# A change to a kernel

A Trainium2 kernel in raw Bass. Each change is traced through the code before it is run; then its result is given, and at the end why.

## The inputs

From the reference program:

~~~python
D_MODEL = 1024
BATCH = 1
SEQ = 512
DEPTH = 1
MEM_LEN = 256
HG_HEADS = 4
HG_KEY_DIM = 128
HG_VAL_DIM = 128
HG_KW = HG_HEADS * HG_KEY_DIM
HG_VW = HG_HEADS * HG_VAL_DIM
HG_CHUNK = 64
ATT_Q_HEADS = 8
ATT_KV_HEADS = 2
ATT_GROUP = ATT_Q_HEADS // ATT_KV_HEADS
ATT_HEAD_DIM = 64
ATT_QW = ATT_Q_HEADS * ATT_HEAD_DIM
ATT_KVW = ATT_KV_HEADS * ATT_HEAD_DIM
WINDOW = 128
ATT_BLOCK = 128
ROPE_THETA = 500000.0
ROT_DIM = ATT_HEAD_DIM // 4
MEM_HEADS = 4
MEM_HEAD_DIM = D_MODEL // MEM_HEADS
D_FF = 2816
CONV_WIDTH = 3
NORM_EPS = 1e-6
IN_SPLITS = (HG_KW, HG_KW, HG_KW, HG_VW, HG_VW, ATT_QW, ATT_KVW, ATT_KVW, D_MODEL, D_MODEL)
IN_COLS = sum(IN_SPLITS)
SPLIT_IDX = [int(c) for c in np.cumsum(IN_SPLITS)[:-1]]
CHUNK = 64
Q_BLOCK = 128
EPS = 1e-6
MLA_HEADS = 8
MLA_NOPE = 64
MLA_ROPE = 32
MLA_V = 64
MLA_Q_RANK = 384
MLA_KV_RANK = 256
ROPE_BASE = 10000.0
MLA_WIDTH = MLA_HEADS * MLA_V
DSA_HEADS = 8
DSA_HEAD_DIM = 64
DSA_WIDTH = DSA_HEADS * DSA_HEAD_DIM
def setup_inputs(seed=0):
    out = dict(first_inputs(seed))
    for name, value in second_inputs(seed + 1).items():
        if name != "x":
            out[name + "_2"] = value
    return out
def setup_inputs(seed=0):
    import zlib
    import numpy as np
    out = dict(_drawn_inputs(seed))
    spreads = {}
    factors = {'norm_mix': 4.625,
     'lower_bounds': 3.299,
     'hg_norm': 6.87,
     'attn_sink': 8.0,
     'norm_mem': 8.0,
     'norm_mem_kv': 8.0,
     'norm_ffn': 3.68,
     'conv_b': 8.0,
     'final_norm': 2.766,
     'norm_g_2': 4.432,
     'g_q_lat_2': 8.0,
     'g_kv_lat_2': 8.0}
    for name, (base, spread) in spreads.items():
        noise = np.random.default_rng([zlib.crc32(name.encode()), seed]).standard_normal(out[name].shape)
        drawn = base * np.exp(spread * noise) if base else spread * noise
        out[name] = __import__('jax').numpy.asarray(drawn.astype(out[name].dtype))
    for name, factor in factors.items():
        out[name] = (out[name] * factor).astype(out[name].dtype)
    return out
~~~

## The kernel

This version passes the check below. Parts that the changes do not touch are left out, as marked.

~~~python
from contextlib import ExitStack
import numpy as np
import concourse.bass as bass
from concourse import mybir
F32, F32R, I32 = mybir.dt.float32, mybir.dt.float32r, mybir.dt.int32
ACT = mybir.ActivationFunctionType
ALU = mybir.AluOpType
AX = mybir.AxisListType
P = 128
S = 512
ST = S // P
D = 1024
DC = D // P
MEM = 256
EPS = 1e-6
# ... lines 16 to 18 left out
HG_HEADS = 4
# ... lines 20 to 22 left out
LQ = LEVELS * HALF
# ... lines 24 to 40 left out
BLK = 8
# ... lines 42 to 49 left out
RAW_AT, TURN_AT = [0, 1, 3, 5], [2, 4, 6, 7]
MIX = [1, 1, 1, 0] * (DC // 2)
# ... lines 52 to 59 stand in the diff
    ("q_idx", [1] * 2), ("w_idx", [1]), ("k_idx", [1]), ("w_turn", [0]), ("q_lat", [1] * 3), ("c_kv", [1] * 2),
    ("k_rope", [1]), ("z_a", [1] * 4), ("uq", [1, 0] * 3), ("ukv_k", [1, 0] * 2), ("ukv_v", [1, 0, 0, 0] * 2),
# ... lines 62 to 64 left out
FIRST, ENDS = {}, []
_slots = 0
for _name, _need in STREAM:
    FIRST[_name] = len(ENDS)
# ... lines 69 to 72 left out
def running(table):
    at, n = {}, 0
    for name, count in table:
        at[name] = n
        n += count
    return at, n
SPLIT, _ = running([("mix", DC), ("rec", 4), ("att", 4), ("merged", DC), ("memory", DC), ("mem", DC),
                    ("mem_out", DC), ("ffn", DC), ("hidden", FC), ("mix2", DC), ("q_lat", 3),
                    ("c_kv", 2), ("y_a", 4), ("y_b", 4), ("merged2", DC)])
NORMS = ["mix", "memory", "mem", "ffn", "final", "mix2", "q_lat", "c_kv", "out"]
CHUNKS = {n: {"q_lat": 3, "c_kv": 2}.get(n, DC) for n in NORMS}
SQUARE, _ = running([(n, CHUNKS[n]) for n in NORMS])
ADDED, _ = running([(n, CHUNKS[n] - 1) for n in NORMS])
# ... lines 86 to 91 stand in the diff
def causal(i):
    return 0, i + 1
# ... lines 94 to 123 left out
AT_R, COLS_R = running(CONST_R)
AT_A, COLS_A = running(CONST_A)
AT_D, COLS_D = running(CONST_D)
def build(nc, stream, xT, memT, pos, vecs, ident_d, const_r, const_a, const_d, sink_d, relb_d, gvec, x1_d, outT):
    with ExitStack() as ctx:
        def sem(name):
            return ctx.enter_context(nc.semaphore(name))
        top = [1152]
        def place(name, shape, dt=F32, at=None):
            size = 4 * int(np.prod(shape[1:]))
            off = -(-top[0] // 32) * 32 if at is None else at
            assert off + size <= 229344, (name, off + size)
            if at is None:
                top[0] = off + size
            return nc.alloc_sbuf_tensor_at(name, shape, dt, offset=off)
        hT0 = top[0]
        hT = place("hT", [P, DC, S])
        nH = place("nH", [P, DC, S], F32R)
        nL = place("nL", [P, DC, S], F32R)
        ring = place("ring", [P, RAW, BLK * P])
        wH = place("wH", [P, SPL, BLK * P], F32R)
        wL = place("wL", [P, SPL, BLK * P], F32R)
# ... lines 146 to 152 stand in the diff
        nt = place("nt", [P, 2, S])
        sgb = place("sgb", [P, 2, S])
# ... lines 155 to 157 left out
        sinks = place("sinks", [P, 8])
        tick = place("tick", [P, 2])
# ... lines 160 to 172 stand in the diff
        gla0 = top[0]
        lf = place("lf", [P, 2, S])
        lftH = place("lftH", [P, 2, ST, P], F32R)
        lftL = place("lftL", [P, 2, ST, P], F32R)
        landing = place("landing", [P, COLS_R], at=top[0])
        E = place("E", [P, 2, 4, S])
        X = place("X", [P, 2, 2, LEVELS * P])
# ... lines 180 to 182 left out
        top[0] = gla0
        recH = place("recH", [P, 4, S], F32R)
        recL = place("recL", [P, 4, S], F32R)
        attH = place("attH", [P, 4, S], F32R)
        attL = place("attL", [P, 4, S], F32R)
# ... lines 188 to 196 stand in the diff
        mgL = place("mgL", [P, DC, S], F32R, at=wx0)
        top[0] = OVER
        memx = place("memx", [P, DC, MEM])
# ... lines 200 to 211 left out
        top[0] = OVER
        aH = place("aH", [P, FC, S], F32R)
        aL = place("aL", [P, FC, S], F32R)
# ... lines 215 to 220 stand in the diff
        wtok = place("wtok", [P, ST, IDX_HEADS])
        gv = place("gv", [8, TOEP])
# ... lines 223 to 231 left out
        top[0] = late0
        qlat = place("qlat", [P, 3, S])
# ... lines 234 to 240 left out
        top[0] = d0
# ... lines 242 to 246 left out
        za = place("za", [P, 4, S])
# ... lines 248 to 251 left out
        top[0] = b0
# ... lines 253 to 256 left out
        top[0] = d0
# ... lines 258 to 260 left out
        mtD = place("mtD", [P, DC, S])
        sgD = place("sgD", [P, 2, S])
# ... lines 263 to 267 left out
        def bank(b):
            return pair[b // 2][:, S * (b % 2):S * (b % 2) + S]
        def vcol(name, c):
            i = VEC[name] + c
            return vec[:, i:i + 1]
# ... lines 273 to 278 left out
        landed = [sem(f"landed{i}") for i in range(RAW)]
        high_done = sem("high_done")
        split_done = sem("split_done")
# ... lines 282 to 292 stand in the diff
            sem(n) for n in ("sq_made", "sq_added", "sum_done", "std_made", "r_made"))
        v_turned = sem("v_turned")
        nt_made, nh_made, nl_made = sem("nt_made"), sem("nh_made"), sem("nl_made")
        sg_made = sem("sg_made")
        x1_made, y_made = sem("x1_made"), sem("y_made")
        rot_done, rot_used, rotated = sem("rot_done"), sem("rot_used"), sem("rotated")
        f_made, lf_made, lf_turned, lh_made, lft_made, zero_one = (
            sem(n) for n in ("f_made", "lf_made", "lf_turned", "lh_made", "lft_made", "zero_one"))
# ... lines 301 to 306 left out
        a_sc, a_max, a_neg, a_exp, a_prob, a_turn, a_pt, a_pv = (
            sem("a_" + n) for n in ("sc", "max", "neg", "exp", "prob", "turn", "pt", "pv"))
        t_sc, t_relu, t_acc = sem("t_sc"), sem("t_relu"), sem("t_acc")
        gv_done, gv_out = sem("gv_done"), sem("gv_out")
        def out_of_bank(eng, g):
            eng.wait_ge(freed[g % 2], g // 2 + 1)
        block = ctx.enter_context(nc.Block())
# ... lines 314 to 320 stand in the diff
            with sp.Fori(0, SLOTS // RAW - 1) as n:
                for r in range(RAW):
                    sp.wait_ge(split_done, RAW * n + r + 1)
                    sp.dma_start(ring[:, r, :], slots[n + 1, r]).then_inc(landed[r], 16)
        @block.gpsimd
        def _(pool):
            pool.memset(ones[:, :], 1.0).then_inc(ones_set, 1)
# ... lines 328 to 344 left out
        def _(pe):
            mm = nc.tensor.matmul
            n_slot, n_phase = [0], [0]
            def barrier():
                n_phase[0] += 1
                pe.drain().then_inc(phase, 1)
                pe.wait_ge(phase, 3 * n_phase[0])
            def norm_sum(name, width=S):
                pe.wait_ge(sq_added, ADDED[name] + CHUNKS[name] - 1)
                if NORMS.index(name):
                    pe.wait_ge(std_made, NORMS.index(name))
                mm(bank(7)[:, :width], ones[:, :], sums[:, :width], start=True, stop=True).then_inc(sum_done, 1)
# ... lines 357 to 373 left out
            def project(stage, c0, n, xs, width=S, inputs=None):
                for c in range(c0, c0 + n):
                    out = open_bank(FIRST[stage] + c)[:, :width]
                    for k, x in enumerate(xs):
# ... lines 378 to 381 left out
                        last = three(out, weight(r, k % BLK), x, k == 0, k == len(xs) - 1)
                        if k % BLK == BLK - 1 or k == len(xs) - 1:
                            last.then_inc(multiplied, 1)
            def turn_chunk(stage, raw, at, k, tiles=ST):
                out_of_bank(pe, FIRST[stage] + raw)
                out = open_bank(FIRST[stage] + at)
                for t in range(tiles):
                    cs = slice(P * t, P * t + P)
                    last = nc.tensor.transpose(out[:, cs], vraw[:, k % 2, cs], ident[:, :])
                last.then_inc(v_turned, 1)
# ... lines 392 to 397 left out
            def halves(stage, first, n_slots, k_n, xs, then=None):
                for s in range(n_slots):
                    g = FIRST[stage] + first(s)
                    r = open_slot()
                    for half in range(2):
# ... lines 403 to 408 stand in the diff
            def rotate(name, n, src, raw, perm):
                m = ROTATE[name] + n
                out_of_bank(pe, raw)
                if m >= 2:
                    pe.wait_ge(rot_used, m - 1)
                mm(bank(2 + m % 2), perm, src, start=True, stop=True).then_inc(rot_done, 1)
            def head_step(h, j):
                if j < 4:
                    project(f"head{h}", j, 1, n_parts, inputs="mix" if h + j == 0 else None)
                else:
                    turn_chunk(f"head{h}", 3, 4, TURNED[f"head{h}"])
            def recurrence(beside):
# ... lines 421 to 466 left out
                def cross_scores(h):
# ... lines 468 to 473 left out
                    for j in range(ST):
# ... lines 475 to 478 left out
                        last = mm(out[:, far], E[:, b, 3, cs], E[:, b, 2, far], start=True, stop=True)
                    last.then_inc(cross_done, 1)
                def output(h):
                    pe.wait_ge(cross_out, h + 1)
                    pe.wait_ge(s_made, ST * (h + 1))
                    pe.wait_ge(exp_done, UNITS * (h + 1) + (2 if h + 1 < HG_HEADS else 0))
                    for j in range(ST):
# ... lines 486 to 493 stand in the diff
                    cross_scores(h)
# ... lines 495 to 563 left out
            def mix_step(stage, k, branch):
# ... lines 565 to 567 left out
                half = k % 4 - 2
# ... lines 569 to 572 left out
                for i in range(4):
                    last = three(out, weight(r, 4 * half + i), branch[i], i == 0, i == 3)
# ... lines 575 to 578 left out
            n_parts = parts(nH, nL, DC)
            pe.wait_ge(ones_set, 2)
            norm_sum("mix")
            pe.wait_ge(ld_a, 48)
            for j in range(5):
# ... lines 584 to 598 stand in the diff
            rotate("first", 4, ka[:, :], FIRST["k_a"], c_a("perm", 0, P))
# ... lines 600 to 603 left out
            def window_value(h, t, bk):
                rows = slice(64 * (h // 4), 64 * (h // 4) + 64)
                return va[:, t, rows], rows
            rec, att = parts(recH, recL, 4), parts(attH, attL, 4)
            def rec_beside(x):
# ... lines 609 to 619 stand in the diff
                stage, k0 = f"mem{h}", TURNED[f"mem{h}"]
# ... lines 621 to 644 left out
            attention("memory", mem_terms, mem_value, mx, mPT, mem_beside)
            project("mem_o", 0, DC, parts(moH, moL, DC), inputs="mem_out")
            norm_sum("ffn")
            barrier()
# ... lines 649 to 655 stand in the diff
            turn_chunk("w_idx", 0, FIRST["w_turn"] - FIRST["w_idx"], TURNED["w_idx"])
            pe.wait_ge(ld_d, 32)
            rows = slice(0, REL_BUCKETS)
            mm(bank(4)[0:8, :], relb[:, :], c_d("onehot", 0, S)[rows, :], start=True, stop=True)
# ... lines 660 to 671 stand in the diff
                    pe.wait_ge(t_relu, n - 1)
                mm(bank(2 + n % 2)[:, :P * (i + 1)], qi[:, h // 4, P * i:P * i + P], kiz[:, h % 4, :P * (i + 1)],
# ... lines 674 to 691 left out
            def dsa_products(x):
# ... lines 693 to 695 left out
                elif stage is not None:
                    project(stage, j, 1, n_parts)
# ... lines 698 to 710 stand in the diff
        @block.scalar
        def _(act):
            A = nc.scalar.activation
            n_phase = [0]
            def barrier():
                n_phase[0] += 1
                act.drain().then_inc(phase, 1)
# ... lines 718 to 724 stand in the diff
                A(dst, b if cols is None else cols(b), ACT.Copy, scale=scale).then_inc(free, 1)
            def squares(name, x, ready, width=S):
                for c in range(CHUNKS[name]):
                    a = ADDED[name] + c - 1
                    ready(c)
                    if c and a >= 2:
                        act.wait_ge(sq_added, a - 1)
                    A(sq[:, a % 2, :width] if c else sums[:, :width], x[:, c, :], ACT.Square).then_inc(sq_made, 1)
            def deviation(name, width=S):
                i = NORMS.index(name)
                act.wait_ge(sum_done, i + 1)
                if i:
                    act.wait_ge(r_made, i)
                A(std[:, :width], bank(7)[:, :width], ACT.Sqrt, scale=1.0 / (P * CHUNKS[name]), bias=EPS).then_inc(std_made, 1)
            def norm(name, x, ready):
                squares(name, x, ready)
                deviation(name)
            def raw_out(stage, at, k, width=S):
                copy_out(stage, at, vraw[:, k % 2, :width], lambda b: b[:, :width])
            def turned_out(stage, at, k, dst, width=S, scale=1.0, few=P):
                act.wait_ge(v_turned, k + 1)
                copy_out(stage, at, dst, lambda b: b[:, :width].rearrange("p (t k) -> p t k", k=P)[:, :, :few], scale)
# ... lines 747 to 756 left out
            def highs(name, dst, chunks, width=S):
                for c in range(chunks):
                    high(name, c, dst[:, c, :], width)
            def sigmoids(stage, chunks):
                for c in chunks:
                    b, _ = product(stage, c)
                    y = SILU[stage] + c
                    if c >= 2:
                        out_of_bank(act, FIRST[stage] + c - 2)
                    A(sgb[:, y % 2, :], b, ACT.Sigmoid).then_inc(sg_made, 1)
# ... lines 767 to 780 left out
            def recurrence(beside):
# ... lines 782 to 788 left out
                def decays(n, width):
# ... lines 790 to 794 left out
                    for b in range(2):
                        last = A(E[:, n % 2, 2 * b:2 * b + 2, :width], two[1 + b][:, :, :width], ACT.Exp)
                    last.then_inc(exp_done, 1)
                def cross_copies(h):
# ... lines 799 to 801 left out
                    for j in range(ST):
                        for a, b in ((0, P * j), (P * j + P, S)):
                            if b > a:
                                last = A(Sg[:, j, a:b], bank(2 + j)[:, a:b], ACT.Copy)
# ... lines 806 to 813 stand in the diff
                    cross_copies(h)
                    decays(n + 2, LQ)
                    beside(h, 1)
# ... lines 817 to 867 left out
            def mix_out(stage, k, sg, before=None):
                if k % 4 < 2:
                    c, ring = 2 * (k // 4) + k % 4, sg.shape[1]
                    y = 4 * (c // 2) + 2 + c % 2
                    if c >= ring:
                        out_of_bank(act, FIRST[stage] + y - 2 * ring)
                    elif before is not None:
                        out_of_bank(act, FIRST[before] + y + 2 * (DC - ring))
                    bk, free = product(stage, k)
                    A(sg[:, c % ring, :], bk, ACT.Sigmoid).then_inc(free, 1)
# ... lines 878 to 884 left out
                    high(name, c, dst[:, c, :])
# ... lines 886 to 919 stand in the diff
            barrier()
            act.dma_start(memx[:, :, :], memT).then_inc(ld_mem, 16)
            squares("memory", memx, lambda c: act.wait_ge(ld_mem, 16), MEM)
# ... lines 923 to 954 left out
            for j in range(FC):
# ... lines 956 to 959 left out
                if j >= 2:
                    out_of_bank(act, FIRST["up"] + 2 * (j - 2) + 1)
                A(sgb[:, j % 2, :], cv[:, j % 2, :], ACT.Sigmoid).then_inc(fsg_made, 1)
# ... lines 963 to 974 stand in the diff
            copy_out("k_idx", 0, ki[:, :])
            turned_out("w_turn", 0, TURNED["w_idx"], wtok[:, :, :], scale=IDXW_SCALE, few=IDX_HEADS)
            act.wait_ge(gv_done, 1)
            A(gv[:, :S], bank(4)[0:8, :], ACT.Copy).then_inc(gv_out, 1)
            A(gv[:, S:], bank(5)[0:8, :TOEP - S], ACT.Copy).then_inc(gv_out, 1)
            act.wait_ge(gv_out, 2)
# ... lines 981 to 996 stand in the diff
                if n >= 2:
                    act.wait_ge(t_acc, n - 1)
                A(rl[:, n % 2, :w], bank(2 + n % 2)[:, :w], ACT.Relu, scale=IDX_SCALE).then_inc(t_relu, 1)
# ... lines 1000 to 1020 left out
            barrier()
            act.wait_ge(st_gvec, 16)
            def load_bias(h, done):
# ... lines 1024 to 1035 stand in the diff
            merge("b_mix", sgD, mg2H, "merged2", "a_mix")
            norm("out", hT, residual("out2"))
            for c in range(DC):
                act.wait_ge(y_made, c + 1)
                act.dma_start(outT[:, c, :], hT[:, c, :]).then_inc(st_out, 16)
            act.wait_ge(st_out, 16 * DC)
        @block.vector
        def _(dve):
            V = nc.vector
            n_phase, n_own = [0], [0]
            def barrier():
                n_phase[0] += 1
                dve.drain().then_inc(phase, 1)
                dve.wait_ge(phase, 3 * n_phase[0])
            def own(ins):
                n_own[0] += 1
                ins.then_inc(dve_own, 1)
                dve.wait_ge(dve_own, n_own[0])
            def product(stage, c):
                g = FIRST[stage] + c
                dve.wait_ge(multiplied, ENDS[g])
                return bank(g % 2), freed[g % 2]
            def open_split(name, c, width=S):
                k = SPLIT[name] + c
                if k >= 2:
                    dve.wait_ge(nl_made, k - 1)
                return nt[:, k % 2, :width]
            def low(name, c, hi, lo, width=S):
                k = SPLIT[name] + c
                dve.wait_ge(nh_made, k + 1)
                V.tensor_tensor(lo[:, c, :], nt[:, k % 2, :width], hi[:, c, :].bitcast(F32),
                                ALU.subtract).then_inc(nl_made, 1)
            def accumulate(name, c, width=S):
                a = ADDED[name] + c - 1
                dve.wait_ge(sq_made, SQUARE[name] + c + 1)
                if a:
                    dve.wait_ge(sq_added, a)
                V.tensor_tensor(sums[:, :width], sums[:, :width], sq[:, a % 2, :width], ALU.add).then_inc(sq_added, 1)
# ... lines 1074 to 1076 left out
            def inverse(name, width=S):
                i = NORMS.index(name)
                dve.wait_ge(std_made, i + 1)
                V.reciprocal(rstd[:, :width], std[:, :width]).then_inc(r_made, 1)
                dve.wait_ge(r_made, i + 1)
            def normed(out, x, gain, c, width=S):
                return V.scalar_tensor_tensor(out=out, in0=x[:, c, :], scalar=vcol(gain, c), in1=rstd[:, :width],
                                              op0=ALU.mult, op1=ALU.mult)
            def norm(name, x, gain, hi, lo, width=S):
                chunks = CHUNKS[name]
                for c in range(chunks):
                    normed(open_split(name, c, width), x, gain, c, width).then_inc(nt_made, 1)
                    if c:
                        low(name, c - 1, hi, lo, width)
                low(name, chunks - 1, hi, lo, width)
            def silu(stage, chunks, dst, scale=None):
                for c in chunks:
                    dve.wait_ge(sg_made, SILU[stage] + c + 1)
                    b, free = product(stage, c)
                    sg = sgb[:, (SILU[stage] + c) % 2, :]
                    if scale is None:
                        V.tensor_tensor(dst[:, c, :], b, sg, ALU.mult).then_inc(free, 1)
                    else:
                        V.scalar_tensor_tensor(out=dst[:, c, :], in0=b, scalar=scale, in1=sg,
                                               op0=ALU.mult, op1=ALU.mult).then_inc(free, 1)
# ... lines 1102 to 1109 left out
            def residual(stage, name):
                for c in range(DC):
                    b, free = product(stage, c)
                    V.tensor_tensor(hT[:, c, :], b, hT[:, c, :], ALU.add).then_inc(free, 1)
                    if c >= 2:
                        accumulate(name, c - 1)
                accumulate(name, DC - 1)
# ... lines 1117 to 1133 left out
            def recurrence():
# ... lines 1135 to 1191 left out
                def queries(h):
                    dve.wait_ge(sg_made, SILU["q_r"] + h + 1)
                    b, free = product(f"head{h}", 2)
                    V.scalar_tensor_tensor(out=qT[:, h, :], in0=b, scalar=HG_SCALE, in1=sgb[:, h % 2, :],
                                           op0=ALU.mult, op1=ALU.mult).then_inc(free, 1)
# ... lines 1197 to 1200 left out
                    tile(h, 0)
                forget(0)
# ... lines 1203 to 1208 stand in the diff
                    select(h, 0)
                    tile(h, 2)
                    if more:
                        forget(h + 1)
                    select(h, 1)
                    tile(h, 3)
# ... lines 1215 to 1221 stand in the diff
                for h in range(HG_HEADS):
                    dve.wait_ge(o_std, h + 1)
                    own(V.reciprocal(E[:, 0, h, :], E[:, 0, h, :]))
                    V.scalar_tensor_tensor(out=qT[:, h, :], in0=qT[:, h, :], scalar=vcol("hg_norm", h), in1=E[:, 0, h, :],
                                           op0=ALU.mult, op1=ALU.mult).then_inc(o_norm, 1)
            def rotary_angles():
                dve.wait_ge(ld_pos, 16)
# ... lines 1229 to 1300 left out
            def mix_pair(stage, p, sg, use):
                for c in (2 * p, 2 * p + 1):
                    out_of_bank(dve, FIRST[stage] + 4 * p + c % 2)
                    src, free = product(stage, 4 * p + 2 + c % 2)
                    use(c, src, sg[:, c % sg.shape[1], :], free)
            def first_branch(stage, p, sg, mt):
                mix_pair(stage, p, sg, lambda c, src, g, free:
                         V.tensor_tensor(mt[:, c, :], src, g, ALU.mult).then_inc(free, 1))
# ... lines 1309 to 1320 left out
            accumulate_all("mix")
            inverse("mix")
# ... lines 1323 to 1329 stand in the diff
                y, g = SILU["g_r"] + c, FIRST["g_r"] + c
                dve.wait_ge(sg_made, y + 1)
                b, free = product("g_r", c)
                out = open_split("rec", c)
                V.tensor_tensor(X[:, c % 2, 0, :S], b, sgb[:, y % 2, :], ALU.mult).then_inc(free, 1)
# ... lines 1335 to 1349 left out
            attention("window", wx, ATT_SCALE, band_mask, attH, attL, sink=True,
                      beside=lambda x: first_branch("rec_mix", x // 8, sgA, mtA) if x % 8 == 6 else None)
# ... lines 1352 to 1368 left out
            for j in range(FC):
# ... lines 1370 to 1374 left out
                V.scalar_tensor_tensor(out=y, in0=x[:, 2:S + 2], scalar=w[2], in1=y,
                                       op0=ALU.mult, op1=ALU.add).then_inc(conv_made, 1)
                dve.wait_ge(fsg_made, j + 1)
                out = open_split("hidden", j)
                b, free = product("up", 2 * j + 1)
                V.tensor_tensor(fu[:, j % 2, :], b, sgb[:, j % 2, :], ALU.mult).then_inc(free, 1)
                out_of_bank(dve, FIRST["up"] + 2 * j + 1)
                V.tensor_tensor(out, fu[:, j % 2, :], y, ALU.mult).then_inc(nt_made, 1)
# ... lines 1383 to 1397 stand in the diff
                V.tensor_scalar(kiz[:, g, :], ki[:, :], c_d("group", g, g + 1), None, ALU.mult).then_inc(kiz_made, 1)
            accumulate_all("q_lat")
# ... lines 1400 to 1411 stand in the diff
                acc = selm[:, at[i]:at[i] + w]
                dve.wait_ge(t_relu, n + 1)
                if h:
                    dve.wait_ge(t_acc, n)
                V.scalar_tensor_tensor(out=acc, in0=rl[:, n % 2, :w], scalar=wtok[:, i, h:h + 1],
                                       in1=acc if h else c_d("causal", S - w, S),
                                       op0=ALU.mult, op1=ALU.add).then_inc(t_acc, 1)
# ... lines 1419 to 1447 left out
            dve.wait_ge(ld_toep, 16 * 4)
            def top_mask(i):
                if i == 0:
                    return causal_mask(0)
                return selm[:, at[i]:at[i] + P * (i + 1)]
            def head_bias(h, i):
                if h >= 4 and i == 0:
# ... lines 1455 to 1461 stand in the diff
            residual("out2", "out")
            inverse("out")
            for c in range(DC):
                normed(hT[:, c, :], hT, "final_g_2", c).then_inc(y_made, 1)
# ... lines 1466 to 1541 left out
    q_r, fz_f, fz_b, i_r, g_r, q_a, k_a, v_a, gate_r, gate_a = np.split(w, cuts, 1)
    q_a = q_a.reshape(D, 2, 4, 64).transpose(0, 2, 1, 3).reshape(D, 512)
# ... lines 1544 to 1548 left out
    q_lat, c_kv, k_rope, z_a, q_b, k_b, v_b, z_b, q_idx, k_idx, w_idx, gate_a2, gate_b2 = np.split(w2, cuts, 1)
    uq = a["w_uq_2"][0].reshape(384, 8, 96)
    uq = np.concatenate([uq[:, :, :64].reshape(384, 512), uq[:, :, 64:].reshape(384, 256)], 1)
    ukv = a["w_ukv_2"][0].reshape(256, 8, 128)
    ukv_k, ukv_v = ukv[:, :, :64].reshape(256, 512), ukv[:, :, 64:].reshape(256, 512)
# ... lines 1554 to 1562 left out
        "q_lat": blocks(q_lat), "c_kv": blocks(c_kv), "k_rope": blocks(np.tile(k_rope, (1, 4))),
# ... lines 1564 to 1595 left out
def kernel(**inputs):
# ... lines 1597 to 1599 left out
    const_r, const_a = constants_a()
# ... lines 1601 to 1608 left out
    ins = [nc.dram_tensor(k, v.shape, mybir.dt.from_np(v.dtype), kind="ExternalInput").ap() for k, v in arrays.items()]
# ... lines 1610 to 1616 left out
~~~

## The check

Each version is built for the chip and then run in the instruction-level simulator with its race detector on. The run must end, and the outputs must be finite and agree with the reference within bounds. A version can fail by a data race, a semaphore race, a deadlock, NaN or inf, wrong values, a read of memory that it has not written, or a refusal by the build. The simulator fills memory that was never written with NaN and refuses most reads of bytes that still belong to an earlier tile.

## Change 1, to the kernel above

~~~diff
--- before.py
+++ after.py
@@ -52,8 +52,8 @@
 MEM_HEAD = [1, 1, 1, 1, 0, 1, 0, 1]
 HEAD = [1, 1, 1, 1, 0]
 STREAM = [
-    ("head0", HEAD), ("head1", HEAD), ("head2", HEAD), ("head3", HEAD), ("q_a", [1] * 4), ("g_r", [1] * 4),
-    ("k_a", [1]), ("v_a", [1, 0]),
+    ("head0", HEAD), ("head1", HEAD), ("head2", HEAD), ("head3", HEAD), ("q_a", [1] * 4),
+    ("k_a", [1]), ("v_a", [1, 0]), ("g_r", [1] * 4),
     ("rec_mix", MIX), ("att_mix", MIX), ("mix_out", [1] * DC),
     ("mem0", MEM_HEAD), ("mem1", MEM_HEAD), ("mem2", MEM_HEAD), ("mem3", MEM_HEAD), ("mem_o", [1] * DC),
     ("up", [1] * (2 * FC)), ("down", [3] * DC),
@@ -86,6 +86,7 @@
 TURNED, _ = running([(f"head{h}", 1) for h in range(HG_HEADS)] + [("v_a", 1)] + [(f"mem{h}", 2) for h in range(MEM_HEADS)]
                     + [("w_idx", 1), ("ukv_v", 4), ("v_b", 4)])
 SILU, _ = running([("q_r", 4), ("g_r", 4), ("z_a", 4), ("z_b", 4)])
+HALF_DONE, _ = running([("uq", 3), ("ukv_k", 2), ("ukv_v", 2)])
 ROTATE, _ = running([("first", 5), ("second", 3)])
 def band(i):
     return max(0, i - 1), min(ST, i + 2)
@@ -146,7 +147,9 @@
         ident = place("ident", [P, P])
         ones = place("ones", [P, P])
         vec = place("vec", [P, VEC_COLS])
+        sq0 = -(-top[0] // 32) * 32
         sq = place("sq", [P, 2, S])
+        sums0 = -(-top[0] // 32) * 32
         sums = place("sums", [P, S])
         std = place("std", [P, S])
         rstd = place("rstd", [P, S])
@@ -160,13 +163,12 @@
         OVER = top[0]
         cA = place("cA", [P, COLS_A])
         cR = place("cR", [P, COLS_R], F32R)
-        q0 = top[0]
         qT = place("qT", [P, HG_HEADS, S])
         kk = place("kk", [P, 2, HG_HEADS, S])
         vr = place("vr", [P, ST, S])
         qa0 = top[0]
         qa = place("qa", [P, 4, S])
-        ka = place("ka", [P, S], at=-(-q0 // 32) * 32)
+        ka = place("ka", [P, S], at=sums0)
         va = place("va", [P, ST, P])
         cosA = place("cosA", [P, S])
         sinA = place("sinA", [P, S])
@@ -188,9 +190,9 @@
         wx0 = top[0]
         wx = place("wx", [P, 4, S])
         wPT = place("wPT", [P, 2, ST, S])
-        posi = place("posi", [P, S], I32, at=wx0)
-        ang = place("ang", [P, S], at=wx0 + 4 * S)
-        turn = place("turn", [P, S], at=wx0 + 8 * S)
+        posi = place("posi", [P, S], I32, at=sq0)
+        ang = place("ang", [P, S], at=sq0 + 4 * S)
+        turn = place("turn", [P, S], at=sums0 + 4 * S)
         mtA = place("mtA", [P, DC, S], at=qa0 - 4 * 12 * S)
         sgA = place("sgA", [P, 4, S], at=qa0 - 4 * 4 * S)
         mgH = place("mgH", [P, DC, S], F32R, at=qa0)
@@ -215,6 +217,7 @@
         gpad = place("gpad", [P, 2, S + 2])
         cv = place("cv", [P, 2, S])
         fu = place("fu", [P, 2, S])
+        sums2 = place("sums2", [P, S], at=229344 - 4 * S)
         top[0] = OVER
         cD = place("cD", [P, COLS_D])
         selm = place("selm", [P, 9 * P])
@@ -282,11 +285,14 @@
         multiplied = sem("multiplied")
         freed = [sem("freed0"), sem("freed1")]
         phase = sem("phase")
-        ld_x, ld_vec, ld_a, ld_pos, ld_mem, ld_d, ld_toep, st_gvec, st_out = (
-            sem(n) for n in ("ld_x", "ld_vec", "ld_a", "ld_pos", "ld_mem", "ld_d", "ld_toep", "st_gvec", "st_out"))
+        ld_vec, ld_a, ld_pos, ld_mem, ld_d, ld_toep, st_gvec, st_out = (
+            sem(n) for n in ("ld_vec", "ld_a", "ld_pos", "ld_mem", "ld_d", "ld_toep", "st_gvec", "st_out"))
         ones_set, borders, angle_s, angle_c, tables, lb_diff, lb_exp = (
             sem(n) for n in ("ones_set", "borders", "angle_s", "angle_c", "tables", "lb_diff", "lb_exp"))
         ld_late = [sem(f"ld_late{h}") for h in range(4)]
+        ld_x = [sem(f"ld_input{i}") for i in range(DC // 2)]
+        half_done = sem("half_done")
+        hg_made, var_made = sem("hg_made"), sem("var_made")
         ld_r, st_x1, ld_x1 = sem("ld_r"), sem("st_x1"), sem("ld_x1")
         dve_own = sem("dve_own")
         sq_made, sq_added, sum_done, std_made, r_made = (
@@ -314,7 +320,8 @@
         @block.sync
         def _(sp):
             for c in range(0, DC, 2):
-                sp.dma_start(hT[:, c:c + 2, :], xT[:, c:c + 2, :]).then_inc(ld_x, 16)
+                sp.dma_start(hT[:, c:c + 2, :], xT[:, c:c + 2, :]).then_inc(ld_x[c // 2], 16)
+            sp.wait_ge(ld_x[-1], 16)
             slots = stream.rearrange("(n r) p m -> n r p m", r=RAW)
             for r in range(RAW):
                 sp.dma_start(ring[:, r, :], slots[0, r]).then_inc(landed[r], 16)
@@ -403,6 +410,8 @@
                         out = open_bank(g + half)
                         for k in range(k_n):
                             last = three(out, weight(r, k_n * half + k), xs[k], k == 0, k == k_n - 1)
+                        if half == 0:
+                            last.then_inc(half_done, 1)
                     last.then_inc(multiplied, 1)
                     if then is not None:
                         then(s)
@@ -486,8 +495,12 @@
                         last = mm(bank(2), vr[:, j, P * h:P * h + P], Sg[:, j, :], start=j == 0, stop=j == ST - 1)
                     last.then_inc(o_done, 1)
                 turn_logs(0)
+                head_step(1, 0)
                 cross_decays(0)
+                head_step(1, 1)
                 tile_decays(0, 0)
+                for j in range(2, 5):
+                    head_step(1, j)
                 for h in range(HG_HEADS):
                     more = h + 1 < HG_HEADS
                     beside(h, 0)
@@ -584,15 +597,18 @@
                 head_step(0, j)
             pe.wait_ge(zero_one, 1)
             def head_beside(h, j):
-                if h + 1 < HG_HEADS:
-                    head_step(h + 1, j)
-                elif j < 4:
+                if h + 2 < HG_HEADS:
+                    head_step(h + 2, j)
+                elif h + 2 == HG_HEADS and j < 4:
                     project("q_a", j, 1, n_parts)
+                elif h + 1 == HG_HEADS and j == 0:
+                    project("k_a", 0, 1, n_parts)
+                elif h + 1 == HG_HEADS and j == 1:
+                    project("v_a", 0, 1, n_parts)
+                elif h + 1 == HG_HEADS and j == 2:
+                    turn_chunk("v_a", 0, 1, TURNED["v_a"])
             recurrence(head_beside)
             project("g_r", 0, 4, n_parts)
-            project("k_a", 0, 1, n_parts)
-            project("v_a", 0, 1, n_parts)
-            turn_chunk("v_a", 0, 1, TURNED["v_a"])
             barrier()
             for c in range(4):
                 rotate("first", c, qa[:, c, :], FIRST["q_a"] + c, c_a("perm", 0, P))
@@ -609,11 +625,12 @@
                 if x % 2 == 0:
                     mix_step("rec_mix", x // 2, rec)
             attention("window", window_terms, window_value, wx, wPT, rec_beside)
-            barrier()
-            for k in range(16):
+            mix_step("att_mix", 0, att)
+            mix_step("att_mix", 1, att)
+            barrier()
+            norm_sum("memory", MEM)
+            for k in range(2, 16):
                 mix_step("att_mix", k, att)
-                if k == 0:
-                    norm_sum("memory", MEM)
             project("mix_out", 0, DC, parts(mgH, mgL, DC), inputs="merged")
             mn_parts = parts(mnH, mnL, DC)
             def mem_step(h, j):
@@ -649,7 +666,8 @@
             project("up", 0, 2 * FC, n_parts, inputs="ffn")
             project("down", 0, DC, parts(aH, aL, FC), inputs="hidden")
             norm_sum("final")
-            norm_sum("mix2")
+            pe.wait_ge(sq_added, ADDED["mix2"] + CHUNKS["mix2"] - 1)
+            mm(bank(6), ones[:, :], sums2[:, :], start=True, stop=True).then_inc(sum_done, 1)
             project("q_idx", 0, 2, n_parts, inputs="mix2")
             project("w_idx", 0, 1, n_parts)
             project("k_idx", 0, 1, n_parts)
@@ -660,12 +678,13 @@
             mm(bank(5)[0:8, :TOEP - S], relb[:, :], c_d("onehot", S, TOEP)[rows, :], start=True, stop=True).then_inc(gv_done, 1)
             project("q_lat", 0, 3, n_parts)
             project("c_kv", 0, 2, n_parts)
+            project("k_rope", 0, 1, n_parts)
             norm_sum("q_lat")
-            project("k_rope", 0, 1, n_parts)
+            project("z_a", 0, 1, n_parts)
             norm_sum("c_kv")
             pe.wait_ge(kiz_made, 4)
             for n in range(3 * IDX_HEADS):
-                if n % 6 == 0:
+                if n and n % 6 == 0:
                     project("z_a", n // 6, 1, n_parts)
                 i, h = n // IDX_HEADS + 1, n % IDX_HEADS
                 if n >= 2:
@@ -698,13 +717,17 @@
             attention("mla", mla_terms, lambda h, t, bk: (vA[:, t, 64 * h:64 * h + 64], head_rows(h)), dx, dPT,
                       dsa_products)
             ya, yb = parts(yaH, yaL, 4), parts(ybH, ybL, 4)
+            mix_step("a_mix", 0, ya)
+            mix_step("a_mix", 1, ya)
             barrier()
             def dsa_terms(h, i, keys):
                 return [(qb[head_rows(h), h // 2, P * i:P * i + P], kb[head_rows(h), h // 2, keys])]
             attention("dsa", dsa_terms, lambda h, t, bk: (vB[:, t, 64 * h:64 * h + 64], head_rows(h)), dx, dPT,
-                      lambda x: mix_step("a_mix", x // 2, ya) if x % 2 == 0 else None)
-            barrier()
-            for k in range(16):
+                      lambda x: mix_step("a_mix", x // 2 + 2, ya) if x % 2 == 0 and x < 28 else None)
+            mix_step("b_mix", 0, yb)
+            mix_step("b_mix", 1, yb)
+            barrier()
+            for k in range(2, 16):
                 mix_step("b_mix", k, yb)
             project("out2", 0, DC, parts(mg2H, mg2L, DC), inputs="merged2")
             norm_sum("out")
@@ -718,7 +741,11 @@
                 act.wait_ge(phase, 3 * n_phase[0])
             def product(stage, c):
                 g = FIRST[stage] + c
-                act.wait_ge(multiplied, ENDS[g])
+                per = {"uq": 2, "ukv_k": 2, "ukv_v": 4}.get(stage)
+                if per is not None and c % per == 0:
+                    act.wait_ge(half_done, HALF_DONE[stage] + c // per + 1)
+                else:
+                    act.wait_ge(multiplied, ENDS[g])
                 return bank(g % 2), freed[g % 2]
             def copy_out(stage, c, dst, cols=None, scale=1.0):
                 b, free = product(stage, c)
@@ -806,8 +833,12 @@
                     last.then_inc(cross_out, 1)
                 logs(0)
                 logs_high(0)
+                head_out(1, 0)
                 decays(0, S)
+                head_out(1, 1)
                 decays(1, LQ)
+                for j in range(2, 5):
+                    head_out(1, j)
                 for h in range(HG_HEADS):
                     n, more = UNITS * h, h + 1 < HG_HEADS
                     beside(h, 0)
@@ -886,34 +917,38 @@
             def residual(stage):
                 return lambda c: out_of_bank(act, FIRST[stage] + c)
             act.dma_start(vec[:, :], vecs).then_inc(ld_vec, 16)
-            act.dma_start(posi[:, :], pos.partition_broadcast(P)).then_inc(ld_pos, 16)
-            act.dma_start(ident[:, :], ident_d).then_inc(ld_a, 16)
-            act.dma_start(landing[:, :], const_r).then_inc(ld_r, 16)
-            act.dma_start(sinks[:, :], sink_d.partition_broadcast(P)).then_inc(ld_a, 16)
-            act.dma_start(cA[:, :], const_a).then_inc(ld_a, 16)
             act.wait_ge(lb_diff, 1)
             A(lbs[:, 16:32], lbs[:, 16:32], ACT.Exp).then_inc(lb_exp, 1)
-            norm("mix", hT, lambda c: act.wait_ge(ld_x, 16 * DC // 2) if c == 0 else None)
+            squares("mix", hT, lambda c: act.wait_ge(ld_x[c // 2], 16))
+            act.dma_start(landing[:, :], const_r).then_inc(ld_r, 16)
+            act.dma_start(ident[:, :], ident_d).then_inc(ld_a, 16)
+            act.dma_start(cA[:, :], const_a).then_inc(ld_a, 16)
+            act.dma_start(sinks[:, :], sink_d.partition_broadcast(P)).then_inc(ld_a, 16)
+            deviation("mix")
+            act.dma_start(posi[:, :], pos.partition_broadcast(P)).then_inc(ld_pos, 16)
             highs("mix", nH, DC)
             for j in range(5):
                 head_out(0, j)
+            def head_beside(h, j):
+                if h + 2 < HG_HEADS:
+                    head_out(h + 2, j)
+                elif h + 2 == HG_HEADS and j < 4:
+                    copy_out("q_a", j, qa[:, j, :])
+                elif h + 1 == HG_HEADS and j == 0:
+                    copy_out("k_a", 0, ka[:, :])
+                elif h + 1 == HG_HEADS and j == 1:
+                    raw_out("v_a", 0, TURNED["v_a"])
+                elif h + 1 == HG_HEADS and j == 2:
+                    turned_out("v_a", 1, TURNED["v_a"], va[:, :, :])
+            recurrence(head_beside)
             act.wait_ge(angle_s, 1)
             A(sinA[:, :], sinA[:, :], ACT.Sin).then_inc(tables, 1)
             act.wait_ge(angle_c, 1)
             A(cosA[:, :], cosA[:, :], ACT.Sin, bias=float(np.pi / 2)).then_inc(tables, 1)
-            def head_beside(h, j):
-                if h + 1 < HG_HEADS:
-                    head_out(h + 1, j)
-                elif j < 4:
-                    copy_out("q_a", j, qa[:, j, :])
-            recurrence(head_beside)
             for c in (2, 3):
                 out_of_bank(act, FIRST[f"head{c}"] + 2)
             sigmoids("g_r", range(4))
             highs("rec", recH, 4)
-            copy_out("k_a", 0, ka[:, :])
-            raw_out("v_a", 0, TURNED["v_a"])
-            turned_out("v_a", 1, TURNED["v_a"], va[:, :, :])
             barrier()
             attention("window", wx, wPT, attH, sink=True,
                       beside=lambda x: mix_out("rec_mix", x // 2, sgA) if x % 2 == 0 else None)
@@ -963,12 +998,25 @@
                 if j >= 1:
                     high("hidden", j - 1, aH[:, j - 1, :])
             high("hidden", FC - 1, aH[:, FC - 1, :])
-            norm("final", hT, residual("down"))
+            for c in range(DC):
+                for n, total in ((0, sums), (1, sums2)):
+                    a = ADDED["final"] + 2 * (c - 1) + n
+                    if n == 0:
+                        out_of_bank(act, FIRST["down"] + c)
+                    else:
+                        act.wait_ge(hg_made, c + 1)
+                    if c:
+                        act.wait_ge(sq_added, a - 1)
+                    A(sq[:, a % 2, :] if c else total[:, :], hT[:, c, :], ACT.Square).then_inc(sq_made, 1)
+            deviation("final")
+            act.wait_ge(sum_done, NORMS.index("mix2") + 1)
+            act.wait_ge(var_made, 1)
+            A(std[:, :], std[:, :], ACT.Sqrt, scale=1.0 / D, bias=EPS).then_inc(std_made, 1)
             act.dma_start(cD[:, :], const_d).then_inc(ld_d, 16)
             act.dma_start(relb[:, :], relb_d).then_inc(ld_d, 16)
-            norm("mix2", hT, lambda c: act.wait_ge(x1_made, c + 1))
+            highs("mix2", nH, DC)
+            act.wait_ge(x1_made, DC)
             act.dma_start(x1_d, hT[:, :, :]).then_inc(st_x1, 16)
-            highs("mix2", nH, DC)
             for c in range(2):
                 copy_out("q_idx", c, qi[:, c, :])
             raw_out("w_idx", 0, TURNED["w_idx"])
@@ -981,16 +1029,18 @@
             act.dma_start(gvec, gv[:, None, :].broadcast_to([8, P, TOEP])).then_inc(st_gvec, 16)
             for c in range(3):
                 copy_out("q_lat", c, qlat[:, c, :])
+            squares("q_lat", qlat, lambda c: out_of_bank(act, FIRST["q_lat"] + c))
             for c in range(2):
                 copy_out("c_kv", c, ckv[:, c, :])
-            norm("q_lat", qlat, lambda c: out_of_bank(act, FIRST["q_lat"] + c))
             copy_out("k_rope", 0, kp[:, :])
+            deviation("q_lat")
             squares("c_kv", ckv, lambda c: out_of_bank(act, FIRST["c_kv"] + c))
             highs("q_lat", qlH, 3)
+            sigmoids("z_a", [0])
             deviation("c_kv")
             highs("c_kv", ckH, 2)
             for n in range(3 * IDX_HEADS):
-                if n % 6 == 0:
+                if n and n % 6 == 0:
                     sigmoids("z_a", [n // 6])
                 w = P * (n // IDX_HEADS + 2)
                 act.wait_ge(t_sc, n + 1)
@@ -1024,12 +1074,14 @@
                 act.dma_start(toep[:, h % 4, :], bass.AP(gvec.tensor, h * P * TOEP + P - 1, [[TOEP - 1, P], [1, S]])).then_inc(done, 16)
             for h in range(4):
                 load_bias(h, ld_toep)
+            mix_out("a_mix", 0, sgD)
+            mix_out("a_mix", 1, sgD)
             def dsa_beside(x):
                 h = x // ST
                 if x % ST == ST - 1 and h < 4:
                     load_bias(h + 4, ld_late[h])
-                if x % 2 == 0:
-                    mix_out("a_mix", x // 2, sgD)
+                if x % 2 == 0 and x < 28:
+                    mix_out("a_mix", x // 2 + 2, sgD)
             attention("dsa", dx, dPT, ybH, beside=dsa_beside)
             barrier()
             act.dma_start(hT[:, :, :], x1_d).then_inc(ld_x1, 16)
@@ -1203,6 +1255,7 @@
                 queries(0)
                 logs_low(0)
                 start(0)
+                queries(1)
                 for h in range(HG_HEADS):
                     more = h + 1 < HG_HEADS
                     tile(h, 1)
@@ -1215,7 +1268,10 @@
                     select(h, 2)
                     if more:
                         logs_low(h + 1)
-                        queries(h + 1)
+                    if h + 2 < HG_HEADS:
+                        queries(h + 2)
+                    if h + 1 == HG_HEADS:
+                        rotary_angles()
                     select(h, 3)
                     if more:
                         start(h + 1)
@@ -1323,7 +1379,6 @@
             norm("mix", hT, "norm_mix", nH, nL)
             dve.wait_ge(ld_r, 16)
             V.tensor_copy(cR[:, :], landing[:, :]).then_inc(zero_one, 1)
-            rotary_angles()
             dve.wait_ge(ld_a, 48)
             recurrence()
             for c in range(4):
@@ -1383,15 +1438,37 @@
                 if j:
                     low("hidden", j - 1, aH, aL)
             low("hidden", FC - 1, aH, aL)
-            residual("down", "final")
+            def add_squares(c):
+                for n, total in ((0, sums), (1, sums2)):
+                    a = ADDED["final"] + 2 * (c - 1) + n
+                    dve.wait_ge(sq_made, SQUARE["final"] + 2 * c + n + 1)
+                    dve.wait_ge(sq_added, a)
+                    V.tensor_tensor(total[:, :], total[:, :], sq[:, a % 2, :], ALU.add).then_inc(sq_added, 1)
+            for c in range(DC):
+                b, free = product("down", c)
+                V.tensor_tensor(hT[:, c, :], b, hT[:, c, :], ALU.add).then_inc(free, 1)
+                out_of_bank(dve, FIRST["down"] + c)
+                dve.wait_ge(sq_made, SQUARE["final"] + 2 * c + 1)
+                V.tensor_scalar(hT[:, c, :], hT[:, c, :], vcol("final_norm", c), None, ALU.mult).then_inc(hg_made, 1)
+                if c >= 2:
+                    add_squares(c - 1)
+            add_squares(DC - 1)
             inverse("final")
+            dve.wait_ge(sum_done, NORMS.index("mix2") + 1)
+            own(V.tensor_tensor(std[:, :], bank(6), rstd[:, :], ALU.mult))
+            V.tensor_tensor(std[:, :], std[:, :], rstd[:, :], ALU.mult).then_inc(var_made, 1)
+            dve.wait_ge(std_made, NORMS.index("mix2") + 1)
+            V.reciprocal(sums[:, :], std[:, :]).then_inc(r_made, 1)
+            dve.wait_ge(r_made, NORMS.index("mix2") + 1)
+            own(V.tensor_tensor(sums[:, :], sums[:, :], rstd[:, :], ALU.mult))
             for c in range(DC):
-                normed(hT[:, c, :], hT, "final_norm", c).then_inc(x1_made, 1)
-                if c >= 2:
-                    accumulate("mix2", c - 1)
-            accumulate("mix2", DC - 1)
-            inverse("mix2")
-            norm("mix2", hT, "norm_g_2", nH, nL)
+                V.scalar_tensor_tensor(out=open_split("mix2", c), in0=hT[:, c, :], scalar=vcol("norm_g_2", c),
+                                       in1=sums[:, :], op0=ALU.mult, op1=ALU.mult).then_inc(nt_made, 1)
+                if c:
+                    low("mix2", c - 1, nH, nL)
+            low("mix2", DC - 1, nH, nL)
+            for c in range(DC):
+                V.tensor_tensor(hT[:, c, :], hT[:, c, :], rstd[:, :], ALU.mult).then_inc(x1_made, 1)
             dve.wait_ge(ld_d, 32)
             out_of_bank(dve, FIRST["k_idx"])
             for g in range(4):
@@ -1400,12 +1477,13 @@
             inverse("q_lat")
             norm("q_lat", qlat, "g_q_lat_2", qlH, qlL)
             accumulate_all("c_kv")
+            silu("z_a", [0], za)
             inverse("c_kv")
             norm("c_kv", ckv, "g_kv_lat_2", ckH, ckL)
             out_of_bank(dve, FIRST["w_turn"])
             at = {1: 0, 2: 2 * P, 3: 5 * P}
             for n in range(3 * IDX_HEADS):
-                if n % 6 == 0:
+                if n and n % 6 == 0:
                     silu("z_a", [n // 6], za)
                 i, h = n // IDX_HEADS + 1, n % IDX_HEADS
                 w = P * (i + 1)
@@ -1455,7 +1533,7 @@
                     dve.wait_ge(ld_late[h - 4], 16)
                 return toep[:, h % 4, S - P * (i + 1):]
             attention("dsa", dx, ATT_SCALE, top_mask, ybH, ybL, gate=zb, bias=head_bias,
-                      beside=lambda x: first_branch("a_mix", x // 8, sgD, mtD) if x % 8 == 6 else None)
+                      beside=lambda x: first_branch("a_mix", x // 8, sgD, mtD) if x % 8 == 2 else None)
             barrier()
             merge("b_mix", sgD, mtD, addD, "merged2", mg2H, mg2L)
             dve.wait_ge(ld_x1, 16)
~~~

### Trace

1. The hunks, in order.
- STREAM: `g_r` moves behind `k_a`, `v_a`. HALF_DONE table is new.
- SBUF: `ka` moves onto `sums`; `posi` and `ang` onto `sq`; `turn` onto `std`; `sums2` is new at 229344 - 2048.
- Semaphores: `ld_x` becomes four, plus `half_done`, `hg_made`, `var_made`.
- PE: `half_done` increment; heads run two ahead; `k_a`/`v_a` during head 3; `att_mix`, `a_mix`, `b_mix` steps 0 and 1 before barriers; mix2's sum goes from `sums2` to bank 6; `k_rope`, `z_a` reordered.
- ACT: `product` waits on `half_done`; constant loads reordered; `Sin` after the recurrence; two squares per chunk for final and mix2; later x1 store.
- DVE: `queries` earlier; `rotary_angles` inside head 3; `add_squares`; fused final/mix2 norm; `first_branch` at `x % 8 == 2`.

2. Could the position load overwrite `sq` while it is still being added? ACT issues `posi` after `deviation("mix")`, which waits `sum_done` >= 1. PE raises that only after `sq_added` >= 7, so both `sq` slots are finished. `turn` covers `std`, whose last reader is the DVE `reciprocal`, earlier on DVE and closed by its `r_made` wait. `ka` covers `sums`, last read by the PE matmul behind `sum_done`. Memory's squares write `sums` again only after the barrier that follows window attention. The overlays close.

3. Are the input chunks all ordered now? Squares wait `ld_x[c // 2]` at 16, one semaphore per DMA, so no DMA shares a count. DVE reads hT after `std_made`, which follows all those waits on ACT. Closed.

4. Do the two-ahead heads stall? Slots: head0 is 0-4, head1 is 5-9. Head1's turn, slot 9, uses bank 1 and needs slot 7 freed by `queries(1)`. DVE reaches that after `start(0)`, whose decays ACT issues before `head_out(1, 2)`, and PE's `tile_decays(0, 0)` precedes `head_step(1, 2)`. In the middle, head h+2's turn needs `queries(h + 2)`, at the place where `queries(h + 1)` stood. At h=2 PE does q_a 0-3 (20-23); at h=3 k_a 24, v_a 25 and 26; g_r is 27-30, matching STREAM. The destinations in `head_out` stand in omitted lines.

5. Mix steps before barriers: k=0 and k=1 have `k % 4 < 2`, the gate steps, so the branch tensors are not read. During dsa PE does k=2 at x=0, k=3 at x=2, and k=15 at x=26. `first_branch(p)` at x=8p+2 needs k up to 4p+3, issued at PE x=8p+2. Step 4p+4 at x=8p+4 needs the bank freed at x=8p+2, the same lag of two as before. Closed.

6. `half_done`: one increment per two-half slot; uq 3, ukv_k 2, ukv_v 2, matching the table. `product` uses it for c=0, 2, 4 of uq, for c=0, 2 of ukv_k and for c=0, 4 of ukv_v. The increment sits on the first half's last matmul, so the bank is complete.

7. The fused norm's algebra: hT holds h*g, `sums2` collects its squares, and bank 6 times rstd twice gives the sum of squares of x1. `scale=1.0 / D` and EPS follow. The DVE operands are one PSUM and one SBUF tensor, which the Trainium skill's page "PSUM — Partial Sum Buffer" allows. In-place uses of `std` and `sums` go through `own`, `var_made`, `std_made` and `r_made`; x1 is then h*g*rstd. The arithmetic is right if both sums are complete.

8. Are both sums complete when PE reads them? `ADDED` gives mix 0, memory 7, mem 14, ffn 21, final 28, mix2 35. `add_squares(c)` uses a = 28 + 2(c-1) + n. For c=1 that is a=28 for `sums`, 29 for `sums2`. For c=4 it is 34 and 35. For c=7 it is 40 and 41, leaving `sq_added` at 42. The mix2 wait is `ADDED["mix2"] + 7` = 42, so `sums2` is complete.

9. The final wait is unchanged: `norm_sum("final")` runs `pe.wait_ge(sq_added, ADDED[name] + CHUNKS[name] - 1)` = 28 + 7 = 35. Value 35 is reached after a=34, chunk 4's addition to `sums`. Chunks 5, 6 and 7 are added at a=36, 38 and 40, so a complete `sums` means `sq_added` >= 41.

10. Does anything else hold PE back? Before `norm_sum` stands `project("down", 0, DC)`. Its c=7 needs the bank of c=5 freed. DVE frees c=5 at its first instruction of that trip, before `add_squares(4)`. Further, DVE's trip c=7 starts with `product("down", 7)`, waiting for PE's last down matmul, and only then come `add_squares(6)` and `add_squares(7)`. PE needs no such additions: 35 is available once `add_squares(4)` has begun its pair. The extra `std_made` >= 4 wait concerns the ffn norm.

11. So `mm(bank(7)..., sums[:, :width])` may read `sums` while DVE executes `V.tensor_tensor(total[:, :], total[:, :], sq...)` for chunks 6 and 7. Does DVE wait for this matmul before those writes? `add_squares` waits only `sq_made` and `sq_added`; ACT's squares wait `freed`, `hg_made` and `sq_added`. The first waits on `sum_done` come after every square on ACT, and after all the additions on DVE. Neither direction is ordered. The page "Trainium Architecture — The Big Picture" says engines run in parallel and synchronize only through semaphores, so nothing implicit closes it.

12. `sums2` at the top of memory overlays an unknown extent, because the full sum of that region stands in omitted lines; its first write is ACT's chunk-0 square, so it is not read unwritten. `z_a` chunk 0 is shifted alike on PE, ACT and DVE.

13. Ranking: the early read of `sums` is met on every schedule, since DVE adds chunks 6 and 7 only after down 7 has been multiplied and PE's threshold does not cover them. A truncated sum would also give wrong values, but the unordered PE read against the DVE writes comes first. The forecast is a data race on `sums` at the final norm.

Verdict before the run: it fails with a data race (chance of passing: 5 in 100).

### Result

The version deadlocked.

~~~text
DeadlockException: Deadlock detected!
simulate(): machine quiescent with 9 timeline(s) still parked — deadlock:
  Core 0: ACT waits for DVE, DVE waits for ACT.
  The program has branches, so an instruction said to be still to come may never run.
  Core 0: ACT is stuck at I-8894 (Activation, kernel.py:1010): sq_added (Sem141) is 28 and must be >= 29. DVE I-11610 (TensorTensor, kernel.py:1446) would add 1, but comes 2 instructions after I-11607, where DVE is stuck; 23 more instructions would add to it.
  Core 0: DVE is stuck at I-11607 (TensorScalarPtr, kernel.py:1452): sq_made (Sem140) is 36 and must be >= 37. ACT I-8894 (Activation, kernel.py:1010) would add 1, but ACT is stuck at it; 24 more instructions would add to it.
  Core 0: PL is stuck at I-285 (TensorTensor, kernel.py:341): multiplied (Sem106) is 149 and must be >= 150. PE I-5295 (Matmult, kernel.py:376) would add 1, but comes 24 instructions after I-5271, where PE is stuck; 77 more instructions would add to it.
  Core 0: PE is stuck at I-5271 (EventSemaphore, just before kernel.py:374): freed0 (Sem107) is 79 and must be >= 80. ACT I-8957 (Activation, kernel.py:752) would add 1, but comes 40 instructions after I-8894, where ACT is stuck; 48 more instructions would add to it.
  Core 0: SP is stuck at I-12926 (FusedRegOps, just before kernel.py:331): sp
~~~

## Trying a fix

ACT is stuck before a square until `sq_added` reaches 29; DVE is stuck before its in-place gain multiply until `sq_made` reaches 37. With `SQUARE["final"]` = 32, 37 is chunk 2's first square. That square has a = 30 and reuses the slot of a = 28, which only `add_squares(1)` releases. The change placed `add_squares(c - 1)` after `dve.wait_ge(sq_made, SQUARE["final"] + 2 * c + 1)`, so each engine waits for the other. PE, opening down 5 while down 3 is unfreed, and Pool wait behind them; the SP line is cut. A repair can add chunk c-1 before waiting for chunk c's square; enlarging `sq` would disturb its overlays. The PE bound that step 9 computes, 35 against the 41 that `sums` needs, belongs to the same doubled counting, so PE must wait for 42 before either sum.

~~~diff
--- before.py
+++ after.py
@@ -666,6 +666,6 @@
             project("up", 0, 2 * FC, n_parts, inputs="ffn")
             project("down", 0, DC, parts(aH, aL, FC), inputs="hidden")
+            pe.wait_ge(sq_added, ADDED["mix2"] + CHUNKS["mix2"] - 1)
             norm_sum("final")
-            pe.wait_ge(sq_added, ADDED["mix2"] + CHUNKS["mix2"] - 1)
             mm(bank(6), ones[:, :], sums2[:, :], start=True, stop=True).then_inc(sum_done, 1)
             project("q_idx", 0, 2, n_parts, inputs="mix2")
@@ -1449,8 +1449,8 @@
                 V.tensor_tensor(hT[:, c, :], b, hT[:, c, :], ALU.add).then_inc(free, 1)
                 out_of_bank(dve, FIRST["down"] + c)
+                if c >= 2:
+                    add_squares(c - 1)
                 dve.wait_ge(sq_made, SQUARE["final"] + 2 * c + 1)
                 V.tensor_scalar(hT[:, c, :], hT[:, c, :], vcol("final_norm", c), None, ALU.mult).then_inc(hg_made, 1)
-                if c >= 2:
-                    add_squares(c - 1)
             add_squares(DC - 1)
             inverse("final")
~~~

On trip c, `add_squares(c - 1)` needs only squares of chunk c-1, whose second one is enabled by `hg_made` from the previous trip. It leaves `sq_added` at 26 + 2c, above the 25 + 2c that ACT's next first square asks for, so the cycle is gone. PE's wait for 42 covers every addition to both sums and neither DVE nor ACT needs PE for them. The remaining risk is in code not yet reached: the place of `sums2`, the earlier `za` write and the `a_mix` and `b_mix` steps. Chance of passing: 77 in 100.

The patched version passed the check.

The pass confirms that the cycle is gone; the patched version was not run on a chip. The patch cures both faults and drops no part of the change, though the PE hunk was not tested alone. "PE must wait for 42 before either sum" overstates: `sums` is complete at 41. "would disturb its overlays" is false: their places are computed from `sq0` and `sums0`. "neither DVE nor ACT needs PE for them" is false: DVE needs the down products, which PE issues earlier. "code not yet reached" is false of the first write of `sums2`: `sq_made` at 36 counts both squares of chunk 0, and the second of them is that write. That nothing still needed lies under `sums2` rests on left-out lines and on the pass.

## Why change 1 failed

The deciding rule is in the code: two in-order streams stop when each holds a wait whose increment stands behind the other's. Before the change, ACT's chunk 2 asked only for 28, already reached, and DVE's `residual` did not wait for that chunk's square before accumulating. The Trainium skill's page "PSUM — Partial Sum Buffer" calls the ScalarE and VectorE queues strict FIFO, so a chip would hang as well (not run).

The trace in hindsight. Step 11 is true but stopped short: it listed "ACT's squares wait `freed`, `hg_made` and `sq_added`" and used the list only to seek an order with PE. Steps 8 to 10 took for granted that the additions happen. No step ran trip c=2 of ACT and DVE side by side, with `add_squares(c - 1)` printed below the new `sq_made` wait.

Step 13's "met on every schedule" is false, since the run stops at chunk 2. Its ranking, that the unordered PE read "comes first", and its forecast of a data race are false for the same reason: PE never reaches that matmul. The race of steps 9 to 11 would follow from the printed waits if the cycle alone were removed; no run met it. The patched version does not have it, because the wait for 42 now precedes `norm_sum("final")`.

To carry over. When the engine that frees the slots of a buffer gains a wait on the engine that fills them, run both through the first trip that reuses a slot. Where the increment that the new wait needs can come only after a slot is freed, the freeing must be issued before that wait.
